# A change to a kernel

A Trainium2 kernel in raw Bass. Each change is traced through the code before it is run; then its result is given, and at the end why.

## The inputs

From the reference program:

~~~python
D_MODEL = 1024
BATCH = 1
SEQ = 256
DEPTH = 2
CTX_LEN = 256
GRID_W = 64
MLA_HEADS = 4
QK_NOPE = 64
QK_ROPE = 32
V_DIM = 64
Q_LORA = 256
KV_LORA = 128
ATTN_W = MLA_HEADS * V_DIM
Q_BLOCK = 128
ROPE_BASE = 10000.0
AXIS_DIM = QK_ROPE // 2
AXIS_FREQS = AXIS_DIM // 2
CONV_W = 256
CONV_K = 31
FOURIER_W = 256
FOURIER_GROUPS = 4
FOURIER_GDIM = FOURIER_W // FOURIER_GROUPS
SGU_W = 256
SGU_GROUPS = 4
SGU_GDIM = SGU_W // SGU_GROUPS
CHUNK = 128
MIX_W = ATTN_W + CONV_W + FOURIER_W + SGU_W
Q_OFF = 0
KV_OFF = Q_OFF + Q_LORA
ROPE_OFF = KV_OFF + KV_LORA
CONV_OFF = ROPE_OFF + QK_ROPE
FOUR_OFF = CONV_OFF + 2 * CONV_W
SGU_OFF = FOUR_OFF + FOURIER_W
GATE_OFF = SGU_OFF + 2 * SGU_W
IN_DIM = GATE_OFF + MIX_W
RMS_EPS = 1e-6
LN_EPS = 1e-5
N_MIX_HEADS = 16
HEAD_DIM = D_MODEL // N_MIX_HEADS
N_HEADS_DIL = 6
DILATED_PAIRS = ((128, 1), (512, 4), (2048, 16))
N_HEADS_DIFF = 4
DIFF_QK_DIM = HEAD_DIM // 2
N_HEADS_SB = 6
D_IN = sum(IN_SIZES)
D_FF = 2816
NORM_EPS = 1e-6
def setup_inputs(seed=0):
    out = dict(first_inputs(seed))
    for name, value in second_inputs(seed + 1).items():
        if name != "x":
            out[name + "_2"] = value
    return out
def setup_inputs(seed=0):
    import zlib
    import numpy as np
    out = dict(_drawn_inputs(seed))
    spreads = {}
    factors = {'ctx': 4.5,
     'b_ada': 3.865,
     'norm_g': 5.325,
     'q_norm_g': 8.0,
     'kv_norm_g': 8.0,
     'conv_b': 8.0,
     'conv_ln_g': 8.0,
     'conv_ln_b': 35.131,
     'b_pw': 25.939,
     'b_fourier': 23.341,
     'sgu_ln_g': 8.0,
     'sgu_ln_b': 8.0,
     'diff_subln_gain_2': 14.577}
    for name, (base, spread) in spreads.items():
        noise = np.random.default_rng([zlib.crc32(name.encode()), seed]).standard_normal(out[name].shape)
        drawn = base * np.exp(spread * noise) if base else spread * noise
        out[name] = __import__('jax').numpy.asarray(drawn.astype(out[name].dtype))
    for name, factor in factors.items():
        out[name] = (out[name] * factor).astype(out[name].dtype)
    return out
~~~

## The kernel

This version passes the check below. Parts that the changes do not touch are left out, as marked.

~~~python
from contextlib import ExitStack
import numpy as np
import concourse.bass as bass
from concourse import mybir
F32 = mybir.dt.float32
F32R = mybir.dt.float32r
ACT = mybir.ActivationFunctionType
ALU = mybir.AluOpType
AXX = mybir.AxisListType.X
P = 128
D = 1024
KD = D // P
T = 256
TT = 512
RMS_EPS = 1e-6
# ... lines 16 to 24 left out
FG_DIM = 64
# ... lines 26 to 31 left out
N_DIL, N_DIFF, N_SB = 6, 4, 6
FF = 2816
FFN_PAIRS = FF // (2 * P)
FFN_CHUNKS = FF // P
FFN_SLOTS = 3 * FFN_PAIRS
# ... lines 37 to 44 stand in the diff
        self.nc, self.ctx, self.table = nc, ctx, table
        self.sems, self.counts = {}, {}
    def sem(self, stage):
        if stage not in self.sems:
            self.sems[stage] = self.ctx.enter_context(self.nc.semaphore(stage))
        return self.sems[stage]
    def done(self, stage, *key):
        s = self.sem(stage)
        self.counts[stage] = self.counts.get(stage, 0) + 1
        self.table[(stage,) + key] = self.counts[stage]
        return s, 1
    def at(self, stage, *key):
        return self.sem(stage), self.table.get((stage,) + key, 1)
def constants():
# ... lines 59 to 66 left out
    scale = 1.0 / np.sqrt(T * FG_DIM)
# ... lines 68 to 127 left out
PROJ2, PB2 = [], {}
for s, (_, kind, blocks) in enumerate(MIX_SLOTS):
# ... lines 130 to 133 left out
for _, kind, blocks, _ in PROJ2:
# ... lines 135 to 139 left out
def program(nc, I, out, table):
    ctx = ExitStack()
    with ctx:
        def sb(name, shape, scope=ctx, dt=F32):
            return scope.enter_context(nc.sbuf_tensor(name, shape, dt))
        M = Marks(nc, ctx, table)
        done, at = M.done, M.at
# ... lines 147 to 151 left out
        X = sb("residual", [P, 2, D])
# ... lines 153 to 157 left out
        stat = sb("stat", [P, 64])
        eps = sb("eps", [P, 4])
        gain_row = sb("gain_row", [P, D])
        ytmp = sb("scaled_out", [P, 2, 512])
        norm_row, norm_diag = ytmp[:, 0, 0:T], ytmp[:, 1, 0:T]
        lam_in = sb("lambda_in", [P, 2, 128])
        lamv = sb("lambda", [P, 2, 8])
        first = ctx.enter_context(ExitStack())
# ... lines 166 to 203 left out
        U = carve(1024).rearrange("p (j n) -> p j n", j=2)
# ... lines 205 to 213 left out
        XN2 = sb("x_scaled_2", [P, 2, D])
# ... lines 215 to 218 left out
        hbuf = sb("hidden", [P, 2, T])
        sgate = sb("silu_gate", [P, 2, T])
        gsum = sb("gate_sum", [P, 2, T])
# ... lines 222 to 231 left out
        unread = sgate[:, :, :].rearrange("p a b -> p (a b)")
# ... lines 233 to 242 left out
        B = [ctx.enter_context(nc.psum_tensor(f"bank{i}", [P, 512], F32)) for i in range(8)]
        slot_loaded = [M.sem(f"slot{i}_loaded") for i in range(RING)]
        s_silu, s_h, s_hh, s_hl = (M.sem(n) for n in ("silu_ready", "hidden_ready", "hidden_high_ready", "hidden_low_ready"))
        s_added, s_gate, s_up = M.sem("gate_parts_added"), M.sem("gate_sum_ready"), M.sem("up_sum_ready")
        s_high, s_low, s_used = (M.sem(n) for n in ("unit_high_ready", "unit_low_ready", "unit_used"))
# ... lines 248 to 258 left out
        def add(name, items):
# ... lines 260 to 282 left out
        SITES = [("ffn", 0), ("mix", 0), ("ffn", 1), ("ffn", 2), ("mix", 1), ("ffn", 3)]
        for kind, n in SITES:
# ... lines 285 to 291 left out
        UNITS2, unit_base = [], []
        for kind, n in SITES:
# ... lines 294 to 323 left out
        def step(v, j, per):
            return v if j is None else j * per + v
        def y_out(i, t, hf):
            return (s_used, unit_base[i + 1]) if (t, hf) == (1, 1) else at("y_ready", "site", i, t, hf)
        def unit_source(U):
            n, half, kind = UNITS2[U]
# ... lines 330 to 357 left out
        def _(sp):
# ... lines 359 to 376 left out
            def ffn(idx):
# ... lines 378 to 406 left out
        def _(pool):
# ... lines 408 to 486 left out
        def _(act):
# ... lines 488 to 527 left out
            def layer(L):
# ... lines 529 to 609 left out
                for j in range(2):
                    act.wait_ge(*at("conv_centred", L, j))
                    A(sq[:, j, 0:nq], cacc[:, j, 0:nq], ACT.Square).then_inc(*done("conv_square", L, j))
# ... lines 613 to 615 left out
                A(stat[:, 40:40 + nq // P], stat[:, 33:33 + 2 * (nq // P):2], ACT.Sqrt, bias=eps[:, 1:2]).then_inc(*done("v_root", L))
                act.wait_ge(*at("conv_var", L))
                act.wait_ge(*at("q_latent", L, 1))
                A(rq[:, 0, 0:nq], B[5][:, 0:nq], ACT.Sqrt, bias=eps[:, 1:2], scale=1.0 / 256).then_inc(*done("conv_root", L))
                gate_silu(3)
                gate_silu(4)
                for q in range(2):
                    act.wait_ge(*at("conv_normalised", L, q))
                    A(csg[:, q, 0:nq], cacc[:, q, 0:nq], ACT.Silu, scale=vT[:, L, R_CLG + q:R_CLG + q + 1], bias=vT[:, L, R_CLB + q:R_CLB + q + 1]).then_inc(*done("conv_act", L, q))
# ... lines 625 to 644 left out
                def weights(i):
                    seg, h, par = UNITS[i] + (i % 2,)
                    keys = TT if seg == 0 else T
                    for qt in range(2):
                        act.wait_ge(*at("neg_max", L, seg, h, qt))
                        A(Pm[par][:, qt, 0:keys], B[qt][:, 0:keys], ACT.Exp, bias=stat[:, 16 + 2 * par + qt:17 + 2 * par + qt], accum_out=stat[:, 20 + 2 * par + qt:21 + 2 * par + qt]).then_inc(*done("exp_ready", L, seg, h, qt))
# ... lines 651 to 656 left out
                UNITS = [(seg, h) for seg in range(nq // T) for h in range(HEADS)]
# ... lines 658 to 678 left out
            def high(U, j=None):
                act.wait_ge(*at_slot(UNITS2[U][0], j))
                if U >= SPLIT:
                    act.wait_ge(s_used, step(U - SPLIT + 1, j, 6))
                A(unit_in(WH, U), unit_source(U), ACT.Copy).then_inc(s_high, 1)
            layer(0)
            layer(1)
            A(stat[:, 60:61], eps[:, 0:1], ACT.Sqrt)
            act.wait_ge(*at("attn", 1, 0, 1))
            for unit in range(EARLY):
                high(unit)
            for t in range(2):
                for hf in range(2):
                    cut = slice(hf * 512, (hf + 1) * 512)
                    act.wait_ge(*x_half(1, t, hf))
                    A(XN2[:, t, cut], X[:, t, cut], ACT.Square, accum_out=stat[:, 2 * t + hf:2 * t + hf + 1]).then_inc(*done("final_squares", t, hf))
                    if hf == 0:
                        act.wait_ge(*at("final_squares", t, 0))
# ... lines 697 to 730 stand in the diff
                    if SITES[i][0] == "ffn":
                        act.wait_ge(*at("eps_scaled", i))
                    for hf in range(2):
                        act.wait_ge(*y_out(i, t, hf))
                        A(unread, B[4 + 2 * t + hf][:, :], ACT.Square, accum_out=stat[:, 32 + 2 * t + hf:33 + 2 * t + hf]).then_inc(*done("y_squares", i, t, hf))
                        if hf == 0:
                            act.wait_ge(*at("y_squares", i, t, 0))
                            A(stat[:, 36 + t:37 + t], stat[:, 32 + 2 * t:33 + 2 * t], ACT.Identity, bias=e, scale=by).then_inc(*done("y_squares", i, t, "scaled"))
                    act.wait_ge(*at("y_squares", i, t, 1))
                    A(stat[:, 38 + t:39 + t], stat[:, 33 + 2 * t:34 + 2 * t], ACT.Sqrt, bias=stat[:, 36 + t:37 + t], scale=by).then_inc(*done("y_root", i, t))
            def ffn(i, n):
                f0 = n * FFN_CHUNKS
                def silu(par, ready, free):
                    act.wait_ge(s_gate, ready)
                    if free is not None:
                        act.wait_ge(s_h, free)
                    A(sgate[:, par, :], gsum[:, par, :], ACT.Silu).then_inc(s_silu, 1)
                def hidden_high(par, ready, used, j=None):
                    act.wait_ge(s_h, ready)
                    if used is not None:
                        act.wait_ge(s_used, step(used + 1, j, 6))
                    A(HBH[:, par, :], hbuf[:, par, :], ACT.Copy).then_inc(s_hh, 1)
# ... lines 753 to 758 stand in the diff
                hidden_high(1, f0 + 2, None)
                high(a + 8)
                high(a + 9)
                high(a + 10)
                last_pair = a + 5 + 6 * (FFN_PAIRS - 2)
                def pair(a, f, j=None):
                    split = [U for U in range(a + 6, a + 12) if U < last_pair + 5]
                    for U in split[0:1]:
                        high(U, j)
                    silu(0, step(f + 1, j, 2), step(f - 1, j, 2))
                    hidden_high(0, step(f + 1, j, 2), a - 1, j)
                    for U in split[1:4]:
                        high(U, j)
                    silu(1, step(f + 2, j, 2), step(f, j, 2))
                    hidden_high(1, step(f + 2, j, 2), a + 2, j)
                    for U in split[4:]:
                        high(U, j)
# ... lines 776 to 791 left out
            def mix(i, n):
                u0 = unit_base[i]
                def projected(first, end):
                    for unit, kind, blocks, tiles in PROJ2[first:end]:
                        if 1 not in tiles:
                            continue
                        for q in range(len(blocks)):
                            high(u0 + unit + q + SPLIT)
# ... lines 800 to 809 left out
                def fractions(*heads):
# ... lines 811 to 813 left out
                    for h in heads:
                        act.wait_ge(*at("z_part", "abs", n, h))
                        A(ZE[:, h, :], ZE[:, h, :], ACT.Exp, scale=-1.0).then_inc(*done("z_part", "exp", n, h))
# ... lines 817 to 839 left out
                projected(18, 20)
                fractions(2, 3)
                projected(20, 22)
                act.wait_ge(*at("ob_sum", n))
                A(unread, B[4][:, :], ACT.Copy).then_inc(*done("ob_part", "copied", n))
                fractions(4, 5)
                for h in range(N_SB):
                    act.wait_ge(*at("z_part", "exp", n, h))
                    A(ZE[:, h, :], ZE[:, h, :], ACT.Ln, bias=1.0).then_inc(*done("z_part", "ln", n, h))
                projected(22, 24)
                act.wait_ge(*at("ob_part", "copied", n))
                A(unread, unread, ACT.Sqrt, bias=eps[:, 0:1]).then_inc(*done("ob_part", "root", n))
                for h in range(N_SB):
                    if h == 4:
                        high(u0 + 30)
                        high(u0 + 31)
# ... lines 856 to 862 stand in the diff
                if i == 1:
                    for m in range(2):
                        act.wait_ge(*at("lambda_part", "sums", m))
                        A(lamv[:, m, 2:4], lamv[:, m, 0:2], ACT.Exp).then_inc(*done("lambda_exp", m))
                (ffn if kind == "ffn" else mix)(i, n)
                site_tail(i)
        @block.vector
        def _(dve):
            TS, STT, TTn, CP = dve.tensor_scalar, dve.scalar_tensor_tensor, dve.tensor_tensor, dve.tensor_copy
            dve.wait_ge(*at("vec_transposed"))
            CP(vT[:, :, :], B[0][:, 0:384].rearrange("p (b n) -> p b n", b=3)).then_inc(*done("vec_T", 0))
            def scale_rows(site, tiles):
                for t in tiles:
                    dve.wait_ge(*at("rms_ready", *site, t))
                    dve.reciprocal(stat[:, 12 + t:13 + t], stat[:, 8 + t:9 + t]).then_inc(*done("inverse", "rms", *site, t))
                    dve.wait_ge(*at("inverse", "rms", *site, t))
                    if site == ("b1", 1):
                        dve.wait_ge(*at("y_ready", "b1", 0, 3 if t == 3 else 2, 1))
                    TS(XN(t), xt(t), stat[:, 12 + t:13 + t], None, ALU.mult).then_inc(*done("x_scaled", *site, t))
            def biased(m, b0, b1, stage):
                c = 64 * m + 2 * b0
                TTn(ada[:, m, b0:b1, :], B[7][:, c:c + 2 * (b1 - b0)].rearrange("p (b v) -> p b v", v=2), vT[:, m, b0:b1].unsqueeze(2).to_broadcast([P, b1 - b0, 2]), ALU.add).then_inc(*done(stage, m))
            def modulation(L):
# ... lines 886 to 893 left out
                STT(adag[:, :, :], ada[:, L, 8:16, :], 1.0, vT[:, L, R_NORM:R_NORM + 8].unsqueeze(2).to_broadcast([P, 8, 2]), ALU.add, ALU.mult).then_inc(*done("ada_ready", L))
            def split_low(u):
                dve.wait_ge(*at("first_high", "weight", u))
                TTn(first_low(u), first_raw(u), first_high(u).bitcast(F32), ALU.subtract).then_inc(*done("first_low", "weight", u))
            def branch_low(b):
                dve.wait_ge(*at("first_high", "branch", b))
                TTn(SGL[:, b, :], SG[:, b, :], SGH[:, b, :].bitcast(F32), ALU.subtract).then_inc(*done("first_low", "branch", b))
            def layer(L):
# ... lines 902 to 908 left out
                for c in range(1, KD, 2):
                    dve.wait_ge(*at("x_T", "b1", L, c))
                    TS(hT[:, c, 0:T], B[XB[L][c]][:, 0:T], adag[:, c, 0:1], ada[:, L, c, 0:1], ALU.mult, ALU.add)
                    TS(hT[:, c, T:TT], B[XB[L][c]][:, T:TT], adag[:, c, 1:2], ada[:, L, c, 1:2], ALU.mult, ALU.add).then_inc(*done("hT_ready_dve", "b1", L, c))
                    if L == 0 and c == 1:
                        split_low(1)
                    if L == 0:
                        for q in (c - 1, c):
                            dve.wait_ge(*at("first_high", "input", q))
                            dve.wait_ge(*at("hT_ready_act" if q % 2 == 0 else "hT_ready_dve", "b1", 0, q))
                            TTn(hL[:, q, :], hT[:, q, :], hH[:, q, :].bitcast(F32), ALU.subtract).then_inc(*done("first_low", "input", q))
# ... lines 920 to 936 left out
                TTn(krot[NOPE:QK, 0:T], B[6][NOPE:QK, 0:T], rcos, ALU.mult).then_inc(*done("key_rope", "cos", L))
                CP(krot[NOPE:QK, T:TT], B[6][NOPE:QK, T:TT]).then_inc(*done("key_rope", "copied", L))
                TTn(ropet[NOPE:QK, 0:T], B[7][NOPE:QK, 0:T], rsin, ALU.mult).then_inc(*done("key_rope", "sin", L))
                dve.wait_ge(*at("key_rope", "cos", L))
                dve.wait_ge(*at("key_rope", "sin", L))
                TTn(krot[NOPE:QK, 0:T], krot[NOPE:QK, 0:T], ropet[NOPE:QK, 0:T], ALU.add).then_inc(*done("key_rope", "ready", L))
# ... lines 943 to 1026 left out
                UNITS = [(seg, h) for seg in range(nq // T) for h in range(HEADS)]
                def row_max(i):
                    seg, h, par = UNITS[i] + (i % 2,)
                    for qt in range(2):
                        dve.wait_ge(*at("scores", L, seg, h, qt))
                        dve.reduce_max(stat[:, 16 + 2 * par + qt:17 + 2 * par + qt], B[qt][:, 0:TT if seg == 0 else T], AXX, negate=True).then_inc(*done("neg_max", L, seg, h, qt))
                def row_scale(i):
                    seg, h, par = UNITS[i] + (i % 2,)
# ... lines 1035 to 1037 left out
                    dve.reciprocal(stat[:, 24 + 2 * par:26 + 2 * par], stat[:, 20 + 2 * par:22 + 2 * par]).then_inc(*done("inverse", "p", L, seg, h))
                    dve.wait_ge(*at("inverse", "p", L, seg, h))
                    for qt in range(2):
                        TS(Pm[par][:, qt, 0:keys], Pm[par][:, qt, 0:keys], stat[:, 24 + 2 * par + qt:25 + 2 * par + qt], None, ALU.mult).then_inc(*done("p_ready", L, seg, h, qt))
                def gated_heads(p):
# ... lines 1043 to 1046 left out
                    TTn(sl, src, sl, ALU.mult).then_inc(*done("attn_ready", L, seg, j))
# ... lines 1048 to 1071 left out
                for t in range(nt):
                    for hf in range(2):
# ... lines 1074 to 1079 left out
                        TTn(ytmp[:, hf, :], B[YB[L][t, hf]][:, :], GB[:, t // 2, hf * 512:(hf + 1) * 512], ALU.mult).then_inc(*done("out_scaled", "b1", L, t, hf))
                        if (t, hf) in ADDED[L]:
                            x = xt(t)[:, hf * 512:(hf + 1) * 512]
                            dve.wait_ge(*at("out_scaled", "b1", L, t, hf))
                            TTn(x, x, ytmp[:, hf, :], ALU.add).then_inc(*done("x_added", L, t, hf))
# ... lines 1085 to 1088 left out
            def conv_steps(L):
                nseg = 2 if L == 0 else 1
                for k in range(CONV_K):
                    for j in range(2):
# ... lines 1093 to 1095 left out
                        if k == 0:
                            dve.wait_ge(*at("glu_ready", L, j))
                            TS(accv, src, w, vT[:, L, R_CB + j:R_CB + j + 1], ALU.mult, ALU.add).then_inc(*done("conv_tap", L, j, k))
                        else:
                            dve.wait_ge(*at("conv_tap", L, j, k - 1))
                            STT(accv, src, w, accv, ALU.mult, ALU.add).then_inc(*done("conv_tap", L, j, k))
                    yield
            def low(U, j=None):
                dve.wait_ge(s_high, step(U + 1, j, 6))
                TTn(unit_in(WL, U), unit_source(U), unit_in(WH, U).bitcast(F32), ALU.subtract).then_inc(s_low, 1)
            layer(0)
            layer(1)
            dve.wait_ge(M.sem("final_loaded"), 16)
            for t in range(2):
                dve.wait_ge(*at("final_root", t))
                dve.reciprocal(stat[:, 12 + t:13 + t], stat[:, 8 + t:9 + t]).then_inc(*done("inverse", "final", t))
                dve.wait_ge(*at("inverse", "final", t))
# ... lines 1113 to 1124 stand in the diff
                    STT(lamv[:, m, 4:5], lamv[:, m, 3:4], init, lamv[:, m, 2:3], ALU.subtract, ALU.subtract).then_inc(*done("lambda_part", "ready", m))
                    TS(lamv[:, m, 5:6], vT[:, 2, R_SUB + m:R_SUB + m + 1], 1.0 - init, None, ALU.mult).then_inc(*done("lambda_part", "gain", m))
            def site_norm(i):
                for c in range(KD):
# ... lines 1129 to 1145 stand in the diff
                    dve.wait_ge(M.sem("gain_loaded"), 16 * (i + 1))
                    cut = slice(hf * 512, (hf + 1) * 512)
                    TTn(XN2[:, t, cut], B[4 + 2 * t + hf][:, :], gain_row[:, cut], ALU.mult).then_inc(*done("y_gained", i, t, hf))
                def update(t):
                    dve.wait_ge(*at("y_root", i, t))
# ... lines 1151 to 1153 left out
                    for hf in range(2):
                        cut = slice(hf * 512, (hf + 1) * 512)
                        dve.wait_ge(*at("y_gained", i, t, hf))
                        STT(X[:, t, cut], XN2[:, t, cut], sc, X[:, t, cut], ALU.mult, ALU.add).then_inc(*done("x_new", i, t, hf))
                for t in range(2):
                    gained(t, 0)
                    gained(t, 1)
# ... lines 1161 to 1185 stand in the diff
                low(a + 7)
                hidden_low(1, f0 + 2)
                low(a + 8)
                low(a + 9)
                low(a + 10)
# ... lines 1191 to 1207 stand in the diff
                with dve.Fori(0, FFN_PAIRS - 3) as j:
                    pair(a + 5, f0 + 2, j)
                pair(a + 5 + 6 * (FFN_PAIRS - 3), f0 + FFN_CHUNKS - 4)
                a, f = last_pair, f0 + FFN_CHUNKS - 2
                gate_sum(0, a + 1, f + 1)
# ... lines 1213 to 1221 stand in the diff
                hidden_low(1, f + 2)
                for U in ahead[2:]:
# ... lines 1224 to 1230 stand in the diff
                        src = B[PB2["v", b]][:, :].rearrange("p (t b n) -> p t b n", t=2, b=2)
                        dst = FV[:, :, :].rearrange("p t (b n) -> p t b n", n=P)[:, :, b:blocks[1] + 1:blocks[1] - b, :]
                        for t in range(2):
                            last = TS(dst[:, t], src[:, t], stat[:, 12 + t:13 + t], None, ALU.mult)
                        last.then_inc(*done("v2_ready", n, b))
# ... lines 1236 to 1248 stand in the diff
                    if u >= 2:
                        dve.wait_ge(*at("exp2_ready", n, u - 2))
                    for qt, (a, w) in enumerate(((0, P), (P, T))):
                        last = dve.tensor_tensor_reduce(out=S2[:, u % 2, a:a + w], in0=B[u % 2][:, a:a + w], in1=alibi[:, hd, a:a + w], scale=-1.0, scalar=-NEG, op0=ALU.add, op1=ALU.min, accum_out=stat[:, 16 + 2 * (u % 2) + qt:17 + 2 * (u % 2) + qt])
                    last.then_inc(*done("neg_max2", n, u))
                def unit_norm(u):
# ... lines 1255 to 1258 left out
                    if second:
                        TS(stat[:, 58:60], stat[:, 54 + 2 * (u % 2):56 + 2 * (u % 2)], lamv[:, n, 4:5], None, ALU.mult).then_inc(*done("lambda_part", "scaled", n, u))
                        dve.wait_ge(*at("lambda_part", "scaled", n, u))
                        dve.wait_ge(*at("p2_ready", n, u - 1))
                        for qt, (a, w) in enumerate(((0, P), (P, T))):
                            last = STT(SS[:, u % 4, a:a + w], SS[:, u % 4, a:a + w], stat[:, 58 + qt:59 + qt], SS[:, (u - 1) % 4, a:a + w], ALU.mult, ALU.add)
# ... lines 1265 to 1268 left out
                def split_out(b, src, stage):
                    CP(HH[:, b, :], src).then_inc(*done("o_part", n, "high", b))
                    dve.wait_ge(*at("o_part", n, "high", b))
                    TTn(HL[:, b, :], src, HH[:, b, :].bitcast(F32), ALU.subtract).then_inc(*done(stage, n, b))
# ... lines 1273 to 1280 left out
                def softplus(h):
                    dve.wait_ge(*at("z_part", "ln", n, h))
                    if h < 4:
                        STT(ZP[:, h, :], B[Z_BANK[h]][:, 0:384], 0.0, ZE[:, h, :], ALU.max, ALU.add).then_inc(*done("softplus_ready", n, h))
                    else:
                        dve.wait_ge(*at("z_positive", n, h))
                        TTn(ZP[:, h, :], ZP[:, h, :], ZE[:, h, :], ALU.add).then_inc(*done("softplus_ready", n, h))
                def log_weight(h):
                    dve.wait_ge(*at("z_less_sum", n, h))
                    STT(ZE[:, h, :], B[h % 4][:, 0:384], 0.0, gap, ALU.min, ALU.add).then_inc(*done("log_weight", n, h))
                def normed(b):
                    dve.wait_ge(*at("ob_part", "root", n))
                    dve.reciprocal(sgate[:, b, :], sgate[:, b, :]).then_inc(*done("ob_inverse", n, b))
                    dve.wait_ge(*at("ob_inverse", n, b))
                    dve.wait_ge(*at("lambda_part", "gain", n))
                    STT(OB2[:, b, :], OB2[:, b, :], lamv[:, n, 5:6], sgate[:, b, :], ALU.mult, ALU.mult).then_inc(*done("o_part", n, "normed", b))
                    dve.wait_ge(*at("o_part", n, "normed", b))
                    split_out(3 + b, OB2[:, b, :], "o_ready")
                def kept(b):
                    dve.wait_ge(*at("ob_ready", n, b))
                    dve.wait_ge(s_used, u0 + 24)
                    split_out(b, OB[:, b, :], "o_ready")
# ... lines 1303 to 1340 stand in the diff
                log_weight(0)
                log_weight(1)
                softplus(4)
                softplus(5)
# ... lines 1345 to 1347 left out
                low(u0 + 28)
                low(u0 + 29)
                normed(0)
                log_weight(4)
                log_weight(5)
                normed(1)
                stick(0)
                low(u0 + 30)
# ... lines 1356 to 1367 stand in the diff
        def _(pe):
            mm, tr = pe.matmul, pe.transpose
            readers = {b: [] for b in range(8)}
            def hand_over(b, *reads):
                old, readers[b] = readers[b], list(reads)
                return old
# ... lines 1374 to 1415 left out
            def layer(L):
# ... lines 1417 to 1682 left out
                UNITS = [(seg, h) for seg in range(nq // T) for h in range(HEADS)]
# ... lines 1684 to 1782 left out
            def site_norm(i):
                def warm(count):
                    for _ in range(count):
                        mm(B[0][:, :], ident, KB[:, 0:512], start=True, stop=True)
                def turned(t, chunks):
                    for c in chunks:
                        half = c // 6
                        if t == 0 and half == 0:
                            for r in hand_over(X_BANK[c], ("input_ready", i, c if c < 4 else c + 2)):
                                pe.wait_ge(*at(*r))
                        pe.wait_ge(*(at("x_new", i - 1, t, c // 4) if i else at("final_scaled", t, c // 4)))
                        last = tr(B[X_BANK[c]][:, half * T + t * P:half * T + (t + 1) * P], X[:, t, c * P:(c + 1) * P], ident)
                        if t and (c < 4 or half):
                            last.then_inc(*done("x_T", "site", i, c if c < 4 else c - 2))
                for r in hand_over(0):
                    pe.wait_ge(*at(*r))
                warm(1 if i else WARM)
                turned(0, (0, 1, 2, 3))
                warm(1)
                turned(0, (4, 5, 6, 7))
                turned(1, (0, 1, 2, 3, 4, 6, 5, 7))
# ... lines 1804 to 1813 left out
            def feature_major(o, U, site=None):
                for k in range(KD):
                    if site is not None:
                        input_part(site, k)
                    last = three(o, lambda x: unit_in(W[x], U)[:, k, :], lambda y: H[y][:, k, :], k == 0, k == KD - 1)
                return last
# ... lines 1820 to 1826 left out
            def ffn(i, n):
                f0 = n * FFN_CHUNKS
                def gate_up(par, U, free, j=None, site=None):
                    if free is not None:
                        pe.wait_ge(s_h, free)
                    for q in range(2):
                        pe.wait_ge(s_low, step(U + q + 1, j, 6))
                        wide_product(B[2 * par + q], U + q, site if q == 0 else None).then_inc(s_used, 1)
                def down_row(par, U, t, first, final):
                    for hf in range(2):
                        last = three(B[4 + 2 * t + hf][:, :], lambda x: HB[x][:, par, t * P:(t + 1) * P], lambda y: W[y][:, U % SPLIT, hf * 512:(hf + 1) * 512], first, final)
                        if final and (t, hf) != (1, 1):
                            last.then_inc(*done("y_ready", "site", i, t, hf))
                    return last
                def down(par, U, ready, first, j=None):
                    pe.wait_ge(s_hl, ready)
                    pe.wait_ge(s_low, step(U + 1, j, 6))
                    for t in range(2):
                        last = down_row(par, U, t, first, False)
                    last.then_inc(s_used, 1)
                a = unit_base[i]
                for r in hand_over(0) + hand_over(1):
                    pe.wait_ge(*at(*r))
                gate_up(0, a, f0 if n else None, None, i)
                norm_sum(i)
                for r in hand_over(2) + hand_over(3):
                    pe.wait_ge(*at(*r))
# ... lines 1854 to 1860 stand in the diff
                    gate_up(0, a, step(f - 1, j, 2), j)
                    down(1, a + 2, step(f, j, 2), False, j)
                    gate_up(1, a + 3, step(f, j, 2), j)
                    down(0, a + 5, step(f + 1, j, 2), False, j)
                with pe.Fori(0, FFN_PAIRS - 3) as j:
                    pair(a + 5, f0 + 2, j)
# ... lines 1867 to 1873 stand in the diff
                        pe.wait_ge(s_hl, f + 1 + par)
                        pe.wait_ge(s_low, a + 6 + par)
                        last = down_row(par, a + 5 + par, t, False, par == 1)
                        if t:
                            last.then_inc(s_used, 1)
            def mix(i, n):
                u0 = unit_base[i]
                def product(unit, kind, blocks, tiles):
                    U, b = u0 + unit, blocks[0]
                    if kind == "qk":
                        for r in hand_over(PB2[kind, b], ("qk_ready", n, b)):
                            pe.wait_ge(*at(*r))
                        pe.wait_ge(s_low, U + 1)
                        feature_major(B[PB2[kind, b]][:, 0:T], U, i if unit == 0 else None).then_inc(s_used, 1)
                    else:
                        if 0 in tiles:
                            for r in hand_over(PB2[kind, b], ("v2_ready", n, b)):
                                pe.wait_ge(*at(*r))
                        pe.wait_ge(s_low, U + 2)
                        wide = [w[:, U % SPLIT:U % SPLIT + 2, :].rearrange("p u (k n) -> p k u n", k=8) for w in W]
                        for t in tiles:
                            o = B[PB2[kind, b]][:, t * T:(t + 1) * T].rearrange("p (u n) -> p u n", u=2)
                            for k in range(KD):
                                last = three(o, lambda x: H[x][:, k, t * P:(t + 1) * P], lambda y: wide[y][:, k], k == 0, k == KD - 1)
                        if 1 in tiles:
                            last.then_inc(s_used, 2)
# ... lines 1900 to 1978 left out
                def out_rows(k, tiles=(0, 1)):
                    U = u0 + 24 + k
                    pe.wait_ge(s_low, U + 1)
                    pe.wait_ge(*at("o_ready", n, k))
                    for t in tiles:
                        for hf in range(2):
                            last = three(B[4 + 2 * t + hf][:, :], lambda x: H[x][:, k, t * P:(t + 1) * P], lambda y: W[y][:, U % SPLIT, hf * 512:(hf + 1) * 512], k == 0, k == KD - 1)
                            if k == KD - 1 and (t, hf) != (1, 1):
                                last.then_inc(*done("y_ready", "site", i, t, hf))
                    if 1 in tiles:
                        last.then_inc(s_used, 1)
# ... lines 1990 to 2026 left out
                for b in range(2):
                    last = mm(B[4][:, b * T:(b + 1) * T], heads2, sgate[:, b, :], start=True, stop=True)
                last.then_inc(*done("ob_sum", n))
                z((4, 5), Z_BANK[4:6], SEEN)
                products(22, 24)
# ... lines 2032 to 2038 stand in the diff
                out_rows(1)
                z((4, 5), (0, 1), AGAIN)
                less_sums(4, 5)
                out_rows(2)
# ... lines 2043 to 2053 left out
            for i, (kind, n) in enumerate(SITES):
# ... lines 2055 to 2089 left out
~~~

## The check

Each version is built for the chip and then run in the instruction-level simulator with its race detector on. The run must end, and the outputs must be finite and agree with the reference within bounds. A version can fail by a data race, a semaphore race, a deadlock, NaN or inf, wrong values, a read of memory that it has not written, or a refusal by the build. The simulator fills memory that was never written with NaN and refuses most reads of bytes that still belong to an earlier tile. The race detector takes semaphore waits and drains, with what follows from them, as order. Queue order serves between TensorE's matmuls and transposes, except in the row-tile case below; on another engine it does not order a compute instruction's write after an earlier compute instruction's read, whatever the distance. It also counts as data races, when nothing orders them, two engines on one PSUM bank and 32-partition quadrant, reads included; two matmuls from different row tiles of one tiling mode into one bank and quadrant; and two Pool instructions in which different Q7 cores both read or both write the same 16 partitions, the cores being counted from each operand's start partition. A wait on an engine's compute instruction covers its earlier compute instructions. Most reads of SBUF or PSUM bytes last written under another tensor's name are refused, padding included.

## Change 1, to the kernel above

~~~diff
--- before.py
+++ after.py
@@ -37,8 +37,8 @@
 NEG = -1.0e30
 RING = 3
 SPLIT = 6
-EARLY = 3
-WARM = 12
+EARLY = 4
+WARM = 6
 X_BANK = (4, 5, 2, 3, 6, 7, 6, 7)
 class Marks:
     def __init__(self, nc, ctx, table):
@@ -697,34 +697,29 @@
                         A(stat[:, 28 + t:29 + t], stat[:, 2 * t:2 * t + 1], ACT.Identity, bias=eps[:, 0:1], scale=1.0 / D).then_inc(*done("final_squares", t, "scaled"))
                 act.wait_ge(*at("final_squares", t, 1))
                 A(stat[:, 8 + t:9 + t], stat[:, 2 * t + 1:2 * t + 2], ACT.Sqrt, bias=stat[:, 28 + t:29 + t], scale=1.0 / D).then_inc(*done("final_root", t))
-            def x_mean(i, t):
+            def x_square(i, t, hf):
+                act.wait_ge(*(at("x_new", i - 1, t, hf) if i else at("final_scaled", t, hf)))
+                A(XN2[:, t, hf * 512:(hf + 1) * 512], X[:, t, hf * 512:(hf + 1) * 512], ACT.Square, accum_out=stat[:, 2 * t + hf:2 * t + hf + 1]).then_inc(*done("sum_squares", "site", i, t, hf))
+            def site_norm(i):
                 for hf in range(2):
-                    act.wait_ge(*(at("x_new", i - 1, t, hf) if i else at("final_scaled", t, hf)))
-                    A(unread, X[:, t, hf * 512:(hf + 1) * 512], ACT.Square, accum_out=stat[:, 2 * t + hf:2 * t + hf + 1]).then_inc(*done("sum_squares", "site", i, t, hf))
-                    act.wait_ge(*at("sum_squares", "site", i, t, hf))
-                    if hf == 0:
-                        A(stat[:, 4 + t:5 + t], stat[:, 2 * t:2 * t + 1], ACT.Identity, bias=eps[:, 0:1], scale=1.0 / D).then_inc(*done("sum_squares", "site", i, t, "scaled"))
-                act.wait_ge(*at("sum_squares", "site", i, t, "scaled"))
-                A(stat[:, 6 + t:7 + t], stat[:, 2 * t + 1:2 * t + 2], ACT.Identity, bias=stat[:, 4 + t:5 + t], scale=1.0 / D).then_inc(*done("x_mean", i, t))
-            def site_norm(i):
-                x_mean(i, 0)
+                    x_square(i, 0, hf)
                 for c in range(KD):
                     act.wait_ge(*at("x_T", "site", i, c if c < 4 else 4 + c % 2))
                     if c >= 6:
                         act.wait_ge(*at("input_ready", i, c - 2))
                     half = c // 6
                     A(HH[:, c, :], B[X_BANK[c]][:, half * T:(half + 1) * T], ACT.Copy, scale=vT[:, 2, R_PRE + 8 * i + c:R_PRE + 8 * i + c + 1]).then_inc(*done("input_high", i, c))
-                high(unit_base[i] + 3)
-                x_mean(i, 1)
-                for t in range(2):
-                    act.wait_ge(*at("x_mean", i, t))
+                for hf in range(2):
+                    x_square(i, 1, hf)
+                act.wait_ge(*at("x_mean", "ready", i))
                 A(stat[:, 8:10], stat[:, 6:8], ACT.Sqrt).then_inc(*done("rms_ready", "site", i))
+                high(unit_base[i] + 4)
                 if SITES[i][0] == "ffn":
                     A(stat[:, 60:61], eps[:, 0:1], ACT.Silu)
-                high(unit_base[i] + 4)
                 act.wait_ge(*at("norm_sum", i))
                 A(norm_row, B[4][:, 0:T], ACT.Copy).then_inc(*done("norm_row", i))
-                high(unit_base[i] + 5)
+                if SITES[i][0] == "mix":
+                    high(unit_base[i] + 5)
             def site_tail(i):
                 for t in range(2):
                     e, by = (stat[:, 10 + t:11 + t], 4.0 / D) if SITES[i][0] == "ffn" else (eps[:, 0:1], 1.0 / D)
@@ -753,6 +748,7 @@
                 a = unit_base[i]
                 silu(0, f0 + 1, f0 if n else None)
                 hidden_high(0, f0 + 1, None)
+                high(a + 5)
                 silu(1, f0 + 2, f0 if n else None)
                 high(a + 6)
                 high(a + 7)
@@ -856,7 +852,7 @@
                     act.wait_ge(*at("log_weight", n, h))
                     A(ZP[:, h, :], ZE[:, h, :], ACT.Exp).then_inc(*done("weight_ready", n, h))
                 A(stat[:, 60:61], eps[:, 0:1], ACT.Sqrt)
-                for U in range(u0 + 32, u0 + 35):
+                for U in range(u0 + 32, u0 + 32 + EARLY):
                     high(U)
             for i, (kind, n) in enumerate(SITES):
                 site_norm(i)
@@ -1113,12 +1109,13 @@
                 for hf in range(2):
                     cut = slice(hf * 512, (hf + 1) * 512)
                     STT(X[:, t, cut], X[:, t, cut], stat[:, 12 + t:13 + t], gain_row[:, cut], ALU.mult, ALU.mult).then_inc(*done("final_scaled", t, hf))
-            def lambdas():
+            def lambda_sums():
                 dve.wait_ge(M.sem("base_loaded"), 64)
                 for m in range(2):
                     for q in range(2):
                         last = dve.tensor_tensor_reduce(out=S2[:, m, q * 32:q * 32 + 32], in0=lam_in[:, m, q * 64:q * 64 + 32], in1=lam_in[:, m, q * 64 + 32:q * 64 + 64], scale=1.0, scalar=0.0, op0=ALU.mult, op1=ALU.add, accum_out=lamv[:, m, q:q + 1])
                     last.then_inc(*done("lambda_part", "sums", m))
+            def lambdas():
                 for m in range(2):
                     init = LAM_INIT[m]
                     dve.wait_ge(*at("lambda_exp", m))
@@ -1129,17 +1126,22 @@
                     half = c // 6
                     dve.wait_ge(*at("input_high", i, c))
                     STT(HL[:, c, :], B[X_BANK[c]][:, half * T:(half + 1) * T], vT[:, 2, R_PRE + 8 * i + c:R_PRE + 8 * i + c + 1], HH[:, c, :].bitcast(F32), ALU.mult, ALU.subtract).then_inc(*done("input_ready", i, c))
-                low(unit_base[i] + 3)
+            def inverse(i):
+                for t in range(2):
+                    for hf in range(2):
+                        dve.wait_ge(*at("sum_squares", "site", i, t, hf))
+                TTn(stat[:, 6:8], stat[:, 0:4:2], stat[:, 1:4:2], ALU.add).then_inc(*done("x_mean", "sum", i))
+                dve.wait_ge(*at("x_mean", "sum", i))
+                TS(stat[:, 6:8], stat[:, 6:8], 1.0 / D, eps[:, 0:1], ALU.mult, ALU.add).then_inc(*done("x_mean", "ready", i))
+                if SITES[i][0] == "ffn":
+                    dve.wait_ge(*at("x_mean", "ready", i))
+                    TS(stat[:, 10:12], stat[:, 6:8], 4 * RMS_EPS, None, ALU.mult).then_inc(*done("eps_scaled", i))
                 dve.wait_ge(*at("rms_ready", "site", i))
                 dve.reciprocal(stat[:, 12:14], stat[:, 8:10]).then_inc(*done("inverse", "rms", "site", i))
                 dve.wait_ge(*at("inverse", "rms", "site", i))
                 for t in range(2):
                     last = TS(norm_diag[:, t * P:(t + 1) * P], ident, stat[:, 12 + t:13 + t], None, ALU.mult)
                 last.then_inc(*done("norm_diag", i))
-                if SITES[i][0] == "ffn":
-                    TS(stat[:, 10:12], stat[:, 6:8], 4 * RMS_EPS, None, ALU.mult).then_inc(*done("eps_scaled", i))
-                for unit in range(4, SPLIT):
-                    low(unit_base[i] + unit)
             def site_tail(i):
                 def gained(t, hf):
                     dve.wait_ge(*at("y_squares", i, t, hf))
@@ -1161,25 +1163,38 @@
                     update(t)
             def ffn(i, n):
                 f0 = n * FFN_CHUNKS
-                def gate_sum(par, used, ready, j=None):
+                def gate_parts(par, used, j=None):
                     dve.wait_ge(s_used, step(used, j, 6))
                     dve.reduce_sum(gsum[:, par, :], B[2 * par][:, :].rearrange("p (h n) -> p n h", h=2), AXX).then_inc(s_added, 1)
-                    dve.wait_ge(s_added, ready)
+                def gate_scaled(par, ready, j=None):
+                    dve.wait_ge(s_added, step(ready - n, j, 2))
                     TTn(gsum[:, par, :], gsum[:, par, :], norm_row, ALU.mult).then_inc(s_gate, 1)
-                def product(par, used, ready, j=None):
+                def gate_sum(par, used, ready, j=None):
+                    gate_parts(par, used, j)
+                    gate_scaled(par, ready, j)
+                def up_parts(par, used, j=None):
                     dve.wait_ge(s_used, step(used, j, 6))
                     dve.reduce_sum(hbuf[:, par, :], B[2 * par + 1][:, :].rearrange("p (h n) -> p n h", h=2), AXX).then_inc(s_up, 1)
-                    dve.wait_ge(s_up, ready)
-                    dve.wait_ge(s_silu, ready)
+                def multiplied(par, ready, j=None):
+                    dve.wait_ge(s_up, step(ready - n, j, 2))
+                    dve.wait_ge(s_silu, step(ready, j, 2))
                     TTn(hbuf[:, par, :], hbuf[:, par, :], sgate[:, par, :], ALU.mult).then_inc(s_h, 1)
+                def product(par, used, ready, j=None):
+                    up_parts(par, used, j)
+                    multiplied(par, ready, j)
                 def hidden_low(par, ready):
                     dve.wait_ge(s_hh, ready)
                     TTn(HBL[:, par, :], hbuf[:, par, :], HBH[:, par, :].bitcast(F32), ALU.subtract).then_inc(s_hl, 1)
                 a = unit_base[i]
+                gate_parts(0, a + 1)
+                inverse(i)
+                up_parts(0, a + 2)
+                low(a + 4)
                 dve.wait_ge(*at("norm_row", i))
-                gate_sum(0, a + 1, f0 + 1)
-                product(0, a + 2, f0 + 1)
+                gate_scaled(0, f0 + 1)
+                multiplied(0, f0 + 1)
                 hidden_low(0, f0 + 1)
+                low(a + 5)
                 gate_sum(1, a + 3, f0 + 2)
                 low(a + 6)
                 product(1, a + 4, f0 + 2)
@@ -1191,17 +1206,17 @@
                 last_pair = a + 5 + 6 * (FFN_PAIRS - 2)
                 def pair(a, f, j=None):
                     split = [U for U in range(a + 6, a + 12) if U < last_pair + 5]
-                    gate_sum(0, a + 1, step(f + 1, j, 2), j)
+                    gate_sum(0, a + 1, f + 1, j)
                     for U in split[0:1]:
                         low(U, j)
-                    product(0, a + 2, step(f + 1, j, 2), j)
+                    product(0, a + 2, f + 1, j)
                     hidden_low(0, step(f + 1, j, 2))
                     for U in split[1:3]:
                         low(U, j)
-                    gate_sum(1, a + 4, step(f + 2, j, 2), j)
+                    gate_sum(1, a + 4, f + 2, j)
                     for U in split[3:4]:
                         low(U, j)
-                    product(1, a + 5, step(f + 2, j, 2), j)
+                    product(1, a + 5, f + 2, j)
                     hidden_low(1, step(f + 2, j, 2))
                     for U in split[4:]:
                         low(U, j)
@@ -1213,9 +1228,12 @@
                 product(0, a + 2, f + 1)
                 hidden_low(0, f + 1)
                 low(a + 5)
-                gate_sum(1, a + 3, f + 2)
+                dve.wait_ge(s_used, a + 3)
+                TTn(gsum[:, 1, :], B[2][:, 0:T], norm_row, ALU.mult).then_inc(s_gate, 1)
                 low(a + 6)
-                product(1, a + 4, f + 2)
+                dve.wait_ge(s_used, a + 4)
+                dve.wait_ge(s_silu, f + 2)
+                TTn(hbuf[:, 1, :], B[3][:, 0:T], sgate[:, 1, :], ALU.mult).then_inc(s_h, 1)
                 ahead = range(a + 7, min(len(UNITS2), a + 7 + EARLY))
                 for U in ahead[:2]:
                     low(U)
@@ -1224,7 +1242,8 @@
                     low(U)
             def mix(i, n):
                 u0 = unit_base[i]
-                def evicted(unit, kind, blocks):
+                def evicted(k):
+                    unit, kind, blocks, _ = PROJ2[k]
                     b = blocks[0]
                     if kind == "v":
                         dve.wait_ge(s_used, u0 + unit + 2)
@@ -1236,13 +1255,6 @@
                     else:
                         dve.wait_ge(s_used, u0 + unit + 1)
                         STT(FQ[:, b, :], B[PB2["qk", b]][:, 0:T], QKSC[b], norm_row, ALU.mult, ALU.mult).then_inc(*done("qk_ready", n, b))
-                def projected(first, end):
-                    for unit, kind, blocks, tiles in PROJ2[first:end]:
-                        if 1 not in tiles:
-                            continue
-                        evicted(unit, kind, blocks)
-                        for q in range(len(blocks)):
-                            low(u0 + unit + q + SPLIT)
                 def unit_bias(u):
                     hd = u if u < N_DIL else N_DIL + (u - N_DIL) // 2
                     dve.wait_ge(*at("scores2", n, u))
@@ -1303,38 +1315,76 @@
                 def stick(b):
                     dve.wait_ge(*at("attn3", n, 2 * b + 1))
                     split_out(5 + b, B[SB_OUT[b]][:, 0:T], "o_ready")
+                if n == 0:
+                    lambda_sums()
+                inverse(i)
                 dve.wait_ge(*at("norm_row", i))
-                projected(0, 4)
+                evicted(0)
+                evicted(1)
+                low(u0 + 4)
+                low(u0 + 5)
+                evicted(2)
+                low(u0 + 6)
+                evicted(3)
+                low(u0 + 7)
                 if n == 0:
                     dve.wait_ge(M.sem("alibi_loaded"), 16)
+                    lambdas()
                 dve.wait_ge(*at("lambda_part", "ready", n))
                 pair(0)
-                projected(4, 6)
+                low(u0 + 8)
+                low(u0 + 9)
+                evicted(4)
+                evicted(5)
+                low(u0 + 10)
                 pair(1)
-                projected(6, 8)
+                low(u0 + 11)
+                evicted(7)
+                low(u0 + 12)
                 pair(2)
                 head_out(0)
-                projected(8, 10)
+                low(u0 + 13)
+                evicted(8)
+                evicted(9)
+                low(u0 + 14)
                 head_out(1)
                 pair(3)
-                projected(10, 12)
+                low(u0 + 15)
+                evicted(11)
+                low(u0 + 16)
                 pair(4)
                 head_out(2)
-                projected(12, 14)
+                low(u0 + 17)
+                evicted(12)
+                evicted(13)
+                low(u0 + 18)
                 pair(5)
-                projected(14, 16)
+                low(u0 + 19)
+                evicted(15)
+                low(u0 + 20)
                 pair(6)
                 head_out(3)
-                projected(16, 20)
+                low(u0 + 21)
+                evicted(16)
+                evicted(17)
+                low(u0 + 22)
+                low(u0 + 23)
+                evicted(18)
+                evicted(19)
+                low(u0 + 24)
                 head_out(4)
-                projected(20, 22)
+                low(u0 + 25)
+                evicted(20)
+                evicted(21)
+                low(u0 + 26)
                 for h in (4, 5):
                     dve.wait_ge(*at("z_part", "abs", n, h))
                     TS(ZP[:, h, :], B[Z_BANK[h]][:, 0:384], 0.0, None, ALU.max).then_inc(*done("z_positive", n, h))
+                low(u0 + 27)
                 softplus(0)
                 softplus(1)
                 kept(0)
-                evicted(*PROJ2[23][:3])
+                evicted(23)
                 softplus(2)
                 softplus(3)
                 kept(1)
@@ -1356,12 +1406,10 @@
                 low(u0 + 31)
                 stick(1)
                 stick(2)
-                for U in range(u0 + 32, u0 + 35):
+                for U in range(u0 + 32, u0 + 32 + EARLY):
                     low(U)
             for i, (kind, n) in enumerate(SITES):
                 site_norm(i)
-                if i == 1:
-                    lambdas()
                 (ffn if kind == "ffn" else mix)(i, n)
                 site_tail(i)
         @block.tensor
@@ -1854,7 +1902,7 @@
                 gate_up(1, a + 2, f0 if n else None)
                 for t in range(2):
                     for hf in range(2):
-                        for r in hand_over(4 + 2 * t + hf, ("x_new", i, t, hf)):
+                        for r in hand_over(4 + 2 * t + hf, ("y_gained", i, t, hf)):
                             pe.wait_ge(*at(*r))
                 down(0, a + 4, f0 + 1, True)
                 def pair(a, f, j=None):
@@ -1867,7 +1915,10 @@
                 pair(a + 5 + 6 * (FFN_PAIRS - 3), f0 + FFN_CHUNKS - 4)
                 a, f = a + 5 + 6 * (FFN_PAIRS - 2), f0 + FFN_CHUNKS - 2
                 gate_up(0, a, f - 1)
-                gate_up(1, a + 2, f)
+                pe.wait_ge(s_h, f)
+                for q in range(2):
+                    pe.wait_ge(s_low, a + 3 + q)
+                    feature_major(B[2 + q][:, 0:T], a + 2 + q).then_inc(s_used, 1)
                 down(1, a + 4, f, False)
                 for t in range(2):
                     for par in range(2):
@@ -2032,7 +2083,7 @@
                 less_sums(0, 1)
                 for t in range(2):
                     for hf in range(2):
-                        for r in hand_over(4 + 2 * t + hf, ("x_new", i, t, hf)):
+                        for r in hand_over(4 + 2 * t + hf, ("y_gained", i, t, hf)):
                             pe.wait_ge(*at(*r))
                 out_rows(0)
                 less_sums(2, 3)
~~~

### Trace

1. The diff, hunk by hunk.
 - Constants: `EARLY` 3→4, `WARM` 12→6.
 - ACT `site_norm`: `x_square` replaces `x_mean`. It writes XN2 and `stat` 0..3; the means move to DVE; `high(+3)` goes; `high(+5)` stays for mix only.
 - ACT `ffn`: `high(a + 5)` now follows `hidden_high(0)`. ACT mix end: units u0+32..35.
 - DVE: `lambdas` is split; `inverse(i)` is new (`stat` 6:8, 8:10, 10:14); three `low` calls leave `site_norm`.
 - DVE `ffn`: `gate_parts`, `gate_scaled`, `up_parts`, `multiplied`; waits become `ready - n`; the last odd chunk reads B[2] and B[3] directly.
 - DVE `mix`: `evicted(k)` and `low` are listed by hand.
 - PE: the handed-over reader becomes `y_gained` (banks 4..7); the last odd chunk uses `feature_major` into 256 columns.

2. Does `x_square` overwrite XN2 while it is still read? Its previous reader is the `update` STT, which signals `x_new` (i-1, t, hf), the very event waited on. At site 0 XN2 and `stat` 0..3 were touched by ACT in `final_squares`; `final_root`, then DVE `final_scaled`, then the wait order those. At the ffn sites the next writer, `gained`, waits on `y_squares`, a later ACT instruction that covers the squares.

3. Do the mean columns agree? Column 2t+hf holds a partial sum. `stat[:, 0:4:2]` is columns 0 and 2, `stat[:, 1:4:2]` is 1 and 3, so column 6+t gets both halves. TS then gives sum/D + `eps[:, 0:1]`, the old value. All four sums are waited for first, and the in-place TS waits on "sum". ACT waits on `("x_mean", "ready", i)` before Sqrt; DVE waits on `rms_ready` before the reciprocal. The `x_mean` stage is now incremented by DVE alone.

4. Is rewriting `stat` 6:8, 10:12 and 12:14 at the next site ordered after reads on DVE's own queue? `eps_scaled` is waited for by ACT in `site_tail`, and `y_root` returns to DVE in `update`. `norm_diag` is consumed by PE's norm sum, which leads to `norm_row`. Columns 12:14 at site 0 were read by `final_scaled`, which ACT awaited before the squares that DVE now awaits. Each has a chain.

5. Counts for `s_added` and `s_up`. FFN_CHUNKS = 22 and one chunk per ffn no longer adds, so each ffn gives 21. At ffn n the base is 21n; `ready - n` for `f0 + 1` is 22n+1-n = 21n+1. Inside `Fori`, j adds 2 per trip, and `step` is applied once because `pair` now passes `f + 1` plain. The last even chunk, f0+21, waits for 21n+21, its own increment. `s_gate` and `s_h` still get 22 from the direct TTn forms, so the ACT waits hold.

6. Can the ffn start deadlock? `gate_parts(0, a + 1)` needs unit a used; PE needs `s_low` a+1, met by the four early units. PE runs both products of `gate_up(0, a, ...)` before the norm sum, so DVE passes it, runs `inverse`, and `up_parts` meets a+2. `low(a + 4)` needs `high` of base+4, which ACT issues before waiting on `norm_sum`. ACT then writes `norm_row`; `gate_scaled`, `silu(0)`, `multiplied`, `hidden_high(0)`, `hidden_low(0)` follow. `high(a + 5)` needs `s_used` a, already true. `gate_up(1, a + 2)` needs `s_low` a+4, also early. PE's first `down` needs unit a+4 low, which precedes.

7. Is `hbuf` par 0 written too early by `up_parts`? Earlier reads in `hidden_low` raised `s_hl`; PE waited on that before the downs that precede unit a. The wait on a+2 covers them. ACT's read was met through `s_hh`.

8. The last odd chunk. At f = f0+20 PE waits `s_h` f, whose increment comes after DVE's last reads of B[2] and B[3]. Units a+2 and a+3 wait `s_low` a+3 and a+4, correct for one unit each. Each increments `s_used` once. DVE reads 256 columns of B[2] after a+3 and of B[3] after a+4, one PSUM input each. Old reads of `hbuf` par 1 by `hidden_low(1, f)` are ordered: `silu` f+2 waits on a later DVE increment, and DVE waits on `s_silu`. `gsum` par 1 was last read by `silu` f, waited for before product f.

9. Is `y_gained` enough to free banks 4..7? `gained` waits `y_squares(i, t, hf)`, so ACT's read is over, and the increment is on DVE's last read of the bank. `update` reads XN2, X and `stat` only. The transposes wait on `x_new` separately for X itself.

10. Do the hand-written mix lists cover everything? Skipped entries are 6, 10, 14, 22; 20 are evicted. Those before odd entries 7, 11, 15, 23 would be the v tile-0 parts: 16 + 4·2 = 24 units, matching output unit base 24. `low` runs 4..27 in the list, then 28..31 outside. Before each `evicted`, the units it needs are low: 7 for entry 7, 9 for 9, 11 for 11, 13 for 13, 15 for 15, 17 for 17, 19 for 19, 21 for 21, 23 for 23.

11. Can a later `low` stall ACT or PE? Before pair(1) lows reach 10 (11 before the change), before pair(2) 12 (13 before); evicted units then reach 5 and 7. PE would have to run products well ahead of the scores to hang; its order there is left out. `low(27)` now follows the waits on `abs` of heads 4 and 5; PE's `products(22, 24)` needs only unit 23, and `out_rows(3)` is the first use of 27.

12. The lambda split. ACT waits for "sums" after `site_norm(1)`; DVE runs `lambda_sums` before `inverse`. `lambdas` waits on `lambda_exp`, needing only those sums; lows 4..7 before it need highs 4..7. Highs 6 and 7 come after ACT's exp, which is not blocked, so no cycle appears. For mix 1 the counts are already met.

13. Early unit 3. Its `low` is gone from `site_norm`; mix end and `ahead` both use `EARLY`. For site 0 ACT uses `range(EARLY)`, while DVE's early lows, ACT's ffn tail and the layout of WH under the first stage are left out. High u0+35 waits `s_used` u0+30, reachable after `stick(0)` and `low(u0 + 29)`.

14. No printed line gives a fault. The riskiest new access is `x_square` on XN2, closed by its wait on `x_new` or `final_scaled`. The residual risk is early unit 3 landing on bytes still used by layer 1, or an unseen order on PE. The forecast is a pass.

Verdict before the run: it passes the check (chance of passing: 73 in 100).

### Result

The version passed the check. It also gave the right result on a Trainium2 chip.

## Why change 1 passed

A near version deadlocked:

~~~text
DeadlockException: Deadlock detected!
simulate(): machine quiescent with 12 timeline(s) still parked — deadlock:
  Core 0: ACT waits for DVE, DVE waits for ACT.
  The program has branches, so an instruction said to be still to come may never run.
  Core 0: ACT is stuck at I-1397 (Activation, kernel.py:862): lambda_part (Sem206) is 0 and must be >= 1. DVE I-11273 (ISA, kernel.py:1116) would add 1, but comes 7 instructions after I-3575, where DVE is stuck; 13 more instructions would add to it.
[cut]
~~~

From that version to this one:

~~~diff
--- before.py
+++ after.py
@@ -1110,5 +1110,5 @@
                     cut = slice(hf * 512, (hf + 1) * 512)
                     STT(X[:, t, cut], X[:, t, cut], stat[:, 12 + t:13 + t], gain_row[:, cut], ALU.mult, ALU.mult).then_inc(*done("final_scaled", t, hf))
-            def lambdas():
+            def lambda_sums():
                 dve.wait_ge(M.sem("base_loaded"), 64)
                 for m in range(2):
@@ -1116,4 +1116,5 @@
                         last = dve.tensor_tensor_reduce(out=S2[:, m, q * 32:q * 32 + 32], in0=lam_in[:, m, q * 64:q * 64 + 32], in1=lam_in[:, m, q * 64 + 32:q * 64 + 64], scale=1.0, scalar=0.0, op0=ALU.mult, op1=ALU.add, accum_out=lamv[:, m, q:q + 1])
                     last.then_inc(*done("lambda_part", "sums", m))
+            def lambdas():
                 for m in range(2):
                     init = LAM_INIT[m]
@@ -1315,4 +1316,6 @@
                     dve.wait_ge(*at("attn3", n, 2 * b + 1))
                     split_out(5 + b, B[SB_OUT[b]][:, 0:T], "o_ready")
+                if n == 0:
+                    lambda_sums()
                 inverse(i)
                 dve.wait_ge(*at("norm_row", i))
~~~

The near version broke at the handshake over the lambdas. In ACT's loop, at `i == 1`, `act.wait_ge(*at("lambda_part", "sums", m))` stands after `site_norm(i)` and before `mix`. ACT therefore issues none of mix's own `high` calls, units u0+6 onward, until DVE has produced the sums; `site_norm` gives it only u0+4 and u0+5.

In the near version the sums sat inside `lambdas()`, with no separate `lambda_sums()`. The call follows `low(u0 + 6)` and `low(u0 + 7)`, and `low` begins with `dve.wait_ge(s_high, ...)`. DVE thus waited for highs that ACT would issue only after the sums. The message shows the cycle: ACT parked with `lambda_part` 0 and needing 1, and the increment at I-11273 seven instructions beyond DVE's stuck I-3575. It does not name that wait; likely it is the one of `low(u0 + 6)`.

Here `if n == 0: lambda_sums()` runs before `inverse(i)` and needs only `base_loaded`. `lambdas()` keeps the part that waits on `lambda_exp`, and ACT can finish that before highs 6 and 7.

The kernel before the change called the whole `lambdas()` ahead of `mix`, which protected it. The rule comes from the code and the message: each engine's queue must reach its increment without first needing an instruction that the waiter issues only after its wait.

The trace in hindsight. The forecast was right. Step 12 decided it: it set the sums before `inverse`, noted that highs 6 and 7 come after ACT's exp, and found that exp not blocked, which is the cycle the near version closed. Step 14 named `x_square` on XN2 as the riskiest access; the near run shows the lambda order was a real one. Steps 11 and 13 left doubts on left-out lines: PE's order of products against scores, DVE's early lows and WH's layout under the first stage. The pass settles these for the simulated order, and the chip run gave the right result.

To carry over. When a block is moved later on one engine's queue, list the waits it now stands behind, and check that none needs an instruction that another engine issues only after that block's increment.
